# A change to a kernel

A Trainium2 kernel in raw Bass. Each change is traced through the code before it is run; then its result is given, and at the end why.

## The inputs

From the reference program:

~~~python
D_MODEL = 1024
BATCH = 1
SEQ = 1024
DEPTH = 2
DEC_BATCH = 8
DEC_SEQ = 8
PAST_LEN = 512
PAGE_SIZE = 128
N_EVEN = (DEPTH + 1) // 2
N_ODD = DEPTH // 2
N_HEADS = 8
HEAD_DIM = 64
N_KV_HEADS = 2
KV_GROUP = N_HEADS // N_KV_HEADS
D_ATTN = N_HEADS * HEAD_DIM
D_KV = N_KV_HEADS * HEAD_DIM
N_IDX_HEADS = 8
D_IDX = 64
TOPK_MAX = 256
Q_BLOCK = 128
ROPE_THETA = 10000.0
POOL_WINDOWS = (2, 4, 8, 16)
N_POOL_GROUPS = 4
D_POOL = D_MODEL // 2
D_POOL_GROUP = D_POOL // N_POOL_GROUPS
POOL_BUF = 15
D_IN_EVEN = D_ATTN + 2 * D_KV + N_IDX_HEADS * D_IDX + D_IDX + N_IDX_HEADS + D_POOL
D_OUT_EVEN = D_ATTN + D_POOL
D_SGU = D_MODEL
N_SGU_HEADS = 8
D_SGU_HEAD = D_SGU // N_SGU_HEADS
CHUNK = 128
D_FF = -(-8 * D_MODEL // (3 * 256)) * 256
EPS = 1e-6
kernel_name = 'hybrid_dsa_pool_gmlp_decode_step'
_drawn_inputs = setup_inputs
def setup_inputs(seed: int = 0) -> dict:
    key = jax.random.key(seed)
    ks = jax.random.split(key, 32)
    f32 = jnp.float32
    n_pages = PAST_LEN // PAGE_SIZE
    n_pool = (DEC_BATCH * n_pages * 5) // 4
    def nrm(k, shape, scale=1.0):
        return scale * jax.random.normal(k, shape, f32)
    def gain(k, shape):
        return 1.0 + 0.05 * jax.random.normal(k, shape, f32)
    page_table = jax.random.permutation(ks[6], n_pool)[:DEC_BATCH * n_pages].reshape(DEC_BATCH, n_pages).astype(jnp.int32)
    return {
        'x_prompt': nrm(ks[0], (BATCH, SEQ, D_MODEL)),
        'x_sample': nrm(ks[1], (DEC_BATCH, DEC_SEQ, D_MODEL)),
        'cache_k': nrm(ks[2], (N_EVEN, n_pool, PAGE_SIZE, N_KV_HEADS, HEAD_DIM)),
        'cache_v': nrm(ks[3], (N_EVEN, n_pool, PAGE_SIZE, N_KV_HEADS, HEAD_DIM)),
        'cache_idx_k': nrm(ks[4], (N_EVEN, n_pool, PAGE_SIZE, D_IDX)),
        'state_pool': nrm(ks[5], (N_EVEN, DEC_BATCH, POOL_BUF, D_POOL)),
        'page_table': page_table,
        'norm_mix_pre': gain(ks[7], (DEPTH, D_MODEL)),
        'norm_mix_post': gain(ks[8], (DEPTH, D_MODEL)),
        'norm_ffn_pre': gain(ks[9], (DEPTH, D_MODEL)),
        'norm_ffn_post': gain(ks[10], (DEPTH, D_MODEL)),
        'w_in_even': nrm(ks[11], (N_EVEN, D_MODEL, D_IN_EVEN), D_MODEL ** -0.5),
        'w_out_even': nrm(ks[12], (N_EVEN, D_OUT_EVEN, D_MODEL), D_OUT_EVEN ** -0.5),
        'w_pool_group': nrm(ks[13], (N_EVEN, N_POOL_GROUPS, D_POOL_GROUP, D_POOL_GROUP), D_POOL_GROUP ** -0.5),
        'pool_scale': gain(ks[14], (N_EVEN, D_POOL)),
        'w_in_odd': nrm(ks[15], (N_ODD, D_MODEL, 2 * D_SGU), D_MODEL ** -0.5),
        'sgu_norm_g': gain(ks[16], (N_ODD, D_SGU)),
        'sgu_norm_b': nrm(ks[17], (N_ODD, D_SGU), 0.02),
        'w_spatial': nrm(ks[18], (N_ODD, N_SGU_HEADS, CHUNK, CHUNK), CHUNK ** -0.5),
        'b_spatial': gain(ks[19], (N_ODD, N_SGU_HEADS, CHUNK)),
        'w_out_odd': nrm(ks[20], (N_ODD, D_SGU, D_MODEL), D_SGU ** -0.5),
        'w_ffn_gate_up': nrm(ks[21], (DEPTH, D_MODEL, 2 * D_FF), D_MODEL ** -0.5),
        'w_ffn_down': nrm(ks[22], (DEPTH, D_FF, D_MODEL), D_FF ** -0.5),
    }
def setup_inputs(seed=0):
    import zlib
    import numpy as np
    out = dict(_drawn_inputs(seed))
    spreads = {}
    factors = {'sgu_norm_b': 2.881}
    for name, (base, spread) in spreads.items():
        noise = np.random.default_rng([zlib.crc32(name.encode()), seed]).standard_normal(out[name].shape)
        drawn = base * np.exp(spread * noise) if base else spread * noise
        out[name] = __import__('jax').numpy.asarray(drawn.astype(out[name].dtype))
    for name, factor in factors.items():
        out[name] = (out[name] * factor).astype(out[name].dtype)
    return out
~~~

## The kernel

This version passes the check below. Parts that the changes do not touch are left out, as marked.

~~~python
from contextlib import ExitStack
import numpy as np
import concourse.bass as bass
from concourse import mybir
F32 = mybir.dt.float32
F32R = mybir.dt.float32r
BF16 = mybir.dt.bfloat16
I32 = mybir.dt.int32
ALU = mybir.AluOpType
ACT = mybir.ActivationFunctionType
AX = mybir.AxisListType
ds = bass.ds
P = 128
D = 1024
NB = D // P
SEQ = 1024
DB, DT = 8, 8
NS = DB * DT
PAST = 512
PAGE = 128
NPG = PAST // PAGE
HEADS, HD = 8, 64
FF = 2816
FH = FF // P // 2
# ... lines 25 to 33 left out
CHOSEN, INVALID, DUMMY, SPLITTER = -3.0e38, -1.0e38, -2.9e38, -2.0e38
MASK = 1.0e30
# ... lines 36 to 57 left out
    inv = np.zeros((P, 64))
# ... lines 59 to 70 left out
    half = HD // 2
# ... lines 72 to 78 left out
    def __init__(self, name, g, kt, iters, nd, free, layer=0, half=0):
        self.name, self.g, self.kt, self.iters, self.nd, self.free = name, g, kt, iters, nd, free
        self.layer, self.half = layer, half
# ... lines 82 to 86 left out
def phases():
    out = [Phase("in", 0, 8, 8, 2, "aa"), Phase("in", 1, 8, 8, 2, "aa")]
    def channel(g, layer):
        for h in range(2):
            out.append(Phase("gu", g, 8, FH, 2, "dd", layer, h))
            out.append(Phase("dn", g, FH, 4, 2, "aa" if h == 0 else "dd", layer, h))
# ... lines 93 to 104 left out
    for ph in out:
        ph.c0, ph.win = chunk, list(win)
        ph.base = {k: v for k, v in freed.items()}
        ph.prev = [(prev.free[p], freed[prev.free[p], p]) if prev else None for p in (0, 1)]
        ph.hb = FH * gus + 1
        gus += ph.name == "gu"
        ph.off = chunk % 2
# ... lines 112 to 116 left out
        ph.end = {k: v for k, v in freed.items()}
# ... lines 118 to 129 left out
def build_kernel(nc, ins, outs):
    ph_list = phases()
    by = {(q.name, q.g, q.layer, q.half): q for q in ph_list}
    def phase(name, g, layer=0, half=0):
        return by[name, g, layer, half]
    with ExitStack() as ctx:
        start = (nc.sbuf_base + 63) // 64 * 64
        cursor = [start]
        def place(name, shape, dt, at=None):
            size = 2 if dt == BF16 else 4
            n = size * int(np.prod(shape[1:]))
            if at is None:
                at = cursor[0]
                cursor[0] = (at + n + 31) // 32 * 32
                assert cursor[0] <= nc.sbuf_usable_end, (name, cursor[0], nc.sbuf_usable_end)
            return nc.alloc_sbuf_tensor_at(name, shape, dt, offset=at), at
        X, x_at = place("resid", [P, NB, T[1]], F32)
        AR, a_at = place("act_split", [P, 2, NB, T[1]], F32R)
        HR, h_at = place("hidden_split", [P, 2, FH, T[1]], F32R)
        Y, y_at = place("mixed", [P, NB, T[1]], F32)
        WR, _ = place("w_raw", [P, 2, FH * P], F32)
# ... lines 151 to 157 stand in the diff
        SA, sa_at = place("scores0", [P, 896], F32)
        SQ, sq_at = place("squares", [P, 2, T[1]], F32)
        TT, tt_at = place("temps", [P, 2, T[1]], F32)
        SS, _ = place("square_sums", [P, 5 * P], F32)
        RT, _ = place("root_rstd", [P, 2, 5], F32)
        CT, ct_at = place("constants", [P, NKEEP], F32)
        GC, _ = place("gains", [P, 84], F32)
        IDB, _ = place("ident_bf16", [P, P], BF16)
        MCB, _ = place("causal_bf16", [P, P], BF16)
        IWT, _ = place("idx_weights_t", [8, NS], F32)
        M8, _ = place("top8", [P, 5, 8], F32)
        NSUM, _ = place("square_totals", [P, 4], F32)
        MX, _ = place("row_stats", [P, 4, 16], F32)
        PGT, _ = place("pages", [1, DB * NPG], I32)
        T16, _ = place("first_windows", [P, 16], F32)
        ZERO, _ = place("zero_columns", [P, 16], F32)
        RB1, eb_at = place("root_of_input1", [P, T[1]], F32)
        EB, _ = place("spread_bf16", [NS, DB, NS], BF16, eb_at)
        def over(name, shape, dt, base, words):
            return place(name, shape, dt, base + 4 * words)[0]
# ... lines 178 to 212 left out
        R = [over("relu_short", [P, 2, 512], F32, h_at, 10624), over("relu", [P, 2, SEQ], F32, y_at, 0)]
        SQX = [over("squares_even", [P, 512], F32, sa_at, 0), over("squares_odd", [P, 512], F32, sb_at, 2816)]
        SQS = over("squares_sample", [P, NB, NS], F32, sb_at, 1664)
# ... lines 216 to 232 stand in the diff
        KTB = over("page_keys_t", [P, 2, PAST], F32, h_at, 512)
        PRS = over("probs_sample", [NS, 2, KCOL], F32, h_at, 1536)
        PTS = over("probs_sample_t", [P, 2, 5 * NS], F32, h_at, 2688)
        MKS = over("mask_sample", [NS, KCOL], BF16, h_at, 3328)
        ZN = over("z_rows", [P, 5, D], F32, h_at, 0)
# ... lines 238 to 248 left out
        PS = ctx.enter_context(nc.psum_tensor("psum", [P, 8, 512], F32))
# ... lines 250 to 252 left out
        x_dram = nc.dram_tensor("resid_spill", [P, NB, T[1]], F32, kind="Internal").ap()
# ... lines 254 to 260 left out
        def S(name):
            if name not in sems:
                sems[name] = ctx.enter_context(nc.semaphore(name))
            return sems[name]
# ... lines 265 to 305 left out
        def norm_at(g, s):
            return 2 + post_at(g, s)
# ... lines 308 to 336 left out
        GAIN_POST = ((G_MIX_POST, 0), (G_FFN_POST, 0), (G_MIX_POST, 1), (G_FFN_POST, 1))
        GAIN_PRE = ((G_FFN_PRE, 0), (G_MIX_PRE, 1), (G_FFN_PRE, 1))
# ... lines 339 to 351 left out
        def kbase(t, kv):
# ... lines 353 to 358 stand in the diff
            return PR_LONG[hh % RING // 4][:, hh % 4, :]
        def items(g):
            out = [("qk", 4 * g, h, 0) for h in range(4)]
            last, done = 4 * g + 3, None
            for t in range(4 * g, 4 * g + 4):
                for kv in range(2):
# ... lines 365 to 376 left out
                    done = ("o", t, kv, 0)
# ... lines 378 to 392 left out
        def _(sp):
# ... lines 394 to 440 left out
            def head(ph):
                load_chunk(ph, 0, ph.off)
                load_chunk(ph, 0, 1 - ph.off)
            def some(ph, first, last):
                for i in range(first, last):
                    load_chunk(ph, i, 0)
                    load_chunk(ph, i, 1)
            def rest(ph, first=1):
                with sp.Fori(first, ph.iters) as i:
                    load_chunk(ph, i, 0)
                    load_chunk(ph, i, 1)
# ... lines 452 to 529 left out
            def first_queries(g):
                if g == 0:
                    sp.wait_ge(S("rope_out"), 20)
                    for b in range(2):
                        sp.wait_ge(S(f"q_out{b}"), 64)
                else:
                    sp.wait_ge(S("h_lo"), 2 * FH + 1)
                sp.dma_start(QR[:], q_dram[g, :, :, 0:P]).then_inc(S("q_in"), 16)
            def next_queries(g, k):
                sp.wait_ge(S("qst_lo"), 2 * (4 * g + k))
                sp.dma_start(QR[:], q_dram[g, :, :, P * k:P * k + P]).then_inc(S("q_in"), 16)
            def attend(g):
# ... lines 542 to 544 left out
                else:
                    sp.wait_ge(S("w_used"), phase("gu", 0, 0, 1).c0 + 2 * FH)
# ... lines 547 to 550 left out
                if g:
                    key_value_pages(0)
                    sp.wait_ge(S("mk"), 6)
                    key_value_pages(1)
# ... lines 555 to 568 stand in the diff
                    sp.dma_start(x0_dram, X[:, :, 0:T[0]]).then_inc(S("x0_out"), 16)
                elif s == 1:
                    sp.dma_start(x0_dram, XH[:]).then_inc(S("x0_out"), 16)
                else:
                    for q in range(2):
                        sp.dma_start(x0_dram[:, 4 * q:4 * q + 4, :], XT[q][:]).then_inc(S("x0_out"), 16)
# ... lines 575 to 580 left out
            def spatial_weights(g):
                if g:
                    sp.wait_ge(S("w_used"), phase("dn", 0, 1, 1).c0 + 8)
# ... lines 584 to 611 left out
            def channel(g, layer, halves_=(0, 1)):
                for half in halves_:
                    for name in ("gu", "dn"):
                        q = phase(name, g, layer, half)
                        head(q)
                        rest(q)
            def gated(g):
# ... lines 619 to 642 left out
                for q in range(2):
                    sp.dma_start(XT[q][:], x0_dram[:, 4 * q:4 * q + 4, :]).then_inc(S("first_in"), 16)
# ... lines 645 to 653 left out
            rest(phase("out", 0))
            ph = phase("gu", 0, 0, 0)
            head(ph)
            some(ph, 1, 3)
            store_resid(0)
# ... lines 659 to 669 stand in the diff
            gated(0)
            ph = phase("gu", 1, 0, 0)
            head(ph)
            some(ph, 1, 7)
# ... lines 674 to 684 left out
            sp.wait_ge(S("w_used"), phase("gu", 0, 1, 1).c0 + 2 * FH)
# ... lines 686 to 702 left out
        def _(pe):
# ... lines 704 to 739 left out
            def first_pair(ph, split, m=None, pre=None, root_at=None):
# ... lines 741 to 769 left out
                first, second = ((WH, a_hi), (WL, a_hi)), ((WH, a_lo),)
# ... lines 771 to 842 left out
            def down(ph):
                def ready(k):
                    if k == 0:
                        pe.wait_ge(S("h_lo"), ph.hb - 1)
                    if k == FH - 1:
                        pe.wait_ge(S("h_lo"), ph.hb)
                with pe.Fori(0, ph.iters) as i:
                    chunk(ph, i, 0, h_hi, h_lo, ready)
                    chunk(ph, i, 1, h_hi, h_lo)
# ... lines 852 to 914 left out
            def in_stage(g):
                ph = phase("in", g)
                c0, off = 512 * g, ph.off
# ... lines 918 to 1053 left out
            def attend(g):
                for kind, t, z, kk in items(g):
                    kc = kbase(t, z) + kk
                    if kind == "qk":
                        h, hh, x = z, 8 * t + z, logits_bank(t, z)
                        n = P * (t + 1)
                        k = 1 if n <= 512 else 2
# ... lines 1061 to 1068 stand in the diff
                            for p in (0, 1):
                                pe.wait_ge(S(f"free_d{p}"), phase("dn", 0, 0, 1).end["d", p])
# ... lines 1071 to 1085 stand in the diff
                            pe.wait_ge(S("p_norm"), 8 * t + 4 * z + 4)
                        wait(pe, S("pt_lo"), kc - 1)
                        for j in range(4):
                            mm = pe.transpose(PS[:, 4 + kc % 2, P * j:P * j + P], probs(8 * t + 4 * z + j)[:, P * kk:P * kk + P], IDENT)
                        mm.then_inc(S("p_tr"), 1)
# ... lines 1091 to 1155 left out
            def gate(g):
# ... lines 1157 to 1173 left out
                def turn(k):
                    x = k % 2
                    _, lo, w = tiles(g)[k]
# ... lines 1177 to 1226 left out
            def turned_rows(src, k, bank, first, last):
                _, lo, w = tiles(1)[k]
# ... lines 1229 to 1238 left out
            def last_rows():
                ph, mp, q = phase("dn", 1, 1, 1), norm_at(1, 3), 8 * post_at(1, 3)
# ... lines 1241 to 1246 left out
                pe.wait_ge(S("sq_p"), 8 * mp + NB)
# ... lines 1248 to 1251 left out
                for k in range(1, 5):
# ... lines 1253 to 1256 left out
                    if k == 4:
                        pe.wait_ge(S("y_cp"), 14)
# ... lines 1259 to 1265 stand in the diff
                for n in range(NB):
                    mm = pe.transpose(PS[:, 4 + n // 4, P * (n % 4):P * (n % 4) + P], XG[:, n, P * k:P * k + P], IDENT)
# ... lines 1268 to 1346 left out
        def _(act):
# ... lines 1348 to 1351 left out
            def loop(ph, take, early=False, unrolled=0, aside=None):
                def body(i, last, made=False):
                    for p in (0, 1):
                        wait(act, S("w_used"), ph.c0 + 2 * i + p + 1)
                        if made and p == 0:
                            pass
                        elif not last:
                            hi_part(ph, i + 1, p)
                        elif ph.next:
                            hi_part(ph.next, 0, p)
                        take(i, p)
                        if aside and isinstance(i, int):
                            aside(2 * i + p)
                if early:
                    body(0, False, True)
                for i in range(unrolled):
                    body(i, i == ph.iters - 1)
                if unrolled == ph.iters:
                    return
                if aside:
                    aside(None)
                with act.Fori(1 if early else unrolled, ph.iters - 1) as i:
                    body(i, False)
                body(ph.iters - 1, True)
# ... lines 1376 to 1390 left out
            def hidden_block(g, s, n):
                m = 8 * pre_at(g, s)
                base, layer = GAIN_PRE[s]
# ... lines 1394 to 1552 left out
            def index_sample(q):
                b, step = divmod(q, 4)
                if step == 0:
                    act.wait_ge(S("ikt_ps"), b + 1)
                    wait(act, S("rel_mm"), b if b > 1 else 0)
                    act.activation(IKTB[b % 2][:], PS[:, 0, :], ACT.Copy).then_inc(S("ikt_cp"), 1)
# ... lines 1559 to 1562 left out
                    act.activation(flat(RN[:]), PS[0:NS, 2, :], ACT.Relu, scale=HD ** -0.5).then_inc(S("rs"), 1)
                if step == 3:
# ... lines 1565 to 1588 stand in the diff
                    act.wait_ge(S("qz0"), 2)
                src = QR[:, :, 0:NS].rearrange("p j (b t) -> p j b t", b=DB)
                dst = QZ[:].rearrange("p b (a j t) -> p a j b t", a=2, j=4)
                act.activation(dst[0:64, 0, j], src[0:64, j], ACT.Copy)
                ins_ = act.activation(dst[64:128, 1, j], src[64:128, j], ACT.Copy)
                if j == 3:
                    ins_.then_inc(S("qz"), 1)
            def attend(g):
                def exponentials(t, z):
                    hh = 8 * t + z
                    act.wait_ge(S("mx"), hh + 1)
                    if t % 4:
                        act.wait_ge(S("p_tr"), kbase(t - 1, z // 4) + t)
                    act.activation(cut(probs(hh)[:, 0:P * (t + 1)], t), logits(t, z), ACT.Exp,
                                   bias=MX[:, 0, hh % 16:hh % 16 + 1], scale=-1.0,
                                   accum_out=MX[:, 2, hh % 16:hh % 16 + 1]).then_inc(S("exp"), 1)
# ... lines 1605 to 1610 left out
                for kind, t, z, kk in items(g):
                    if late and (kind == "qk" or kind == "tr" and kk == 0):
                        exponentials(*late.pop())
                    if kind == "qk":
                        if z == 4 and t % 4 < 3:
                            queries(t + 1, 0)
# ... lines 1617 to 1624 stand in the diff
                        act.wait_ge(S("p_tr"), kc + 1)
                        wait(act, S("pv_mm"), kc - 1)
                        act.activation(PT[:, kc % 2, 0, :], PS[:, 4 + kc % 2, :], ACT.Copy).then_inc(S("pt_hi"), 1)
# ... lines 1628 to 1631 left out
                    elif kind == "o":
                        act.wait_ge(S("pv_mm"), kbase(t, z) + t + 1)
                        at = slice(P * (t - 4 * g), P * (t - 4 * g) + P)
                        act.activation(AR[64 * z:64 * z + 64, 0, 0:4, at],
                                       PS[64 * z:64 * z + 64, 6 + z, :].rearrange("p (j q) -> p j q", j=4), ACT.Copy).then_inc(S("o_hi"), 1)
# ... lines 1637 to 1664 left out
            def out_like(ph, mp, aside=None):
                g = ph.g
                def take(i, p):
                    n = 2 * i + p
                    wait(act, S("ss_p"), 7 * mp + n - 1)
                    act.activation(hv(SQ[:, p, 0:T[g]], g), lin(p, g), ACT.Square).then_inc(S("sq_p"), 1)
                    act.activation(hv(flat(Y[:, ds(n, 1), 0:T[g]]), g), lin(p, g), ACT.Copy).then_inc(S(f"free_a{p}"), 1)
                loop(ph, take, unrolled=ph.iters if aside else 0, aside=aside)
            def gate_up(ph, early=False, aside=None):
                g = ph.g
                def take(i, p):
# ... lines 1676 to 1678 left out
                    else:
                        wait(act, S("free_d1"), ph.base["d", 1] + i + 1)
# ... lines 1681 to 1687 stand in the diff
                def second(i, p):
                    n = 2 * i + p
                    wait(act, S(f"free_d{p}"), ph.base["d", p] + i + 1)
                    wait(act, S("ss_p"), 7 * mp + n - 1)
                    act.activation(SQ[:, p, 0:T[g]], flat(Y[:, ds(n, 1), 0:T[g]]), ACT.Square).then_inc(S("sq_p"), 1)
                def last(i, p):
                    n = 2 * i + p
                    second(i, p)
                    act.wait_ge(S("sq_p"), 8 * mp + n + 1)
                    dst = Y[:, n, 0:T[g]] if g else YG[:, n, :]
                    act.activation(dst, Y[:, n, 0:T[g]], ACT.Identity, scale=gain(G_FFN_POST, 1, n)).then_inc(S("x_t"), 1)
                if ph.half:
                    warm(ACT.Sqrt)
                if ph.half == 0 and (g, ph.layer) in ((1, 0), (0, 1)):
                    act.wait_ge(S("a_lo"), 8 * a_at_(*((0, 2) if g else (1, 1))) + 8)
                if ph.half and ph.layer == 0 and g:
                    act.wait_ge(S("ss_x"), 8 * hid(0, 2) + 8)
                if ph.half and ph.layer and g == 0:
                    act.wait_ge(S("ss_x"), 8 * hid(1, 1) + 8)
# ... lines 1707 to 1713 stand in the diff
                    return
                e = 0 if g == 0 else 1
                m = pre_at(g, s)
                base, layer = GAIN_PRE[s]
                for n in range(NB):
                    act.wait_ge(S("x_new"), 8 * m + n + 1)
                    act.activation(AR[:, 0, n, 0:T[g]], X[:, n, 0:T[g]], ACT.Identity, scale=gain(base, layer, n)).then_inc(S("a_hi"), 1)
                    act.activation(Y[:, n, 0:T[g]], X[:, n, 0:T[g]], ACT.Identity, scale=gain(base, layer, n)).then_inc(S("z_in"), 1)
# ... lines 1722 to 1727 left out
                    act.activation(odd_square(n, g) if n % 2 else even_square(n, g), X[:, n, 0:T[g]], ACT.Square).then_inc(S("sq_m"), 1)
# ... lines 1729 to 1849 left out
            def channel_aside(g, s):
                at = GU_AT[1 - g]
                def aside(c):
                    if c is None:
                        if (g, s) == (0, 2):
                            act.wait_ge(S("x0_out"), 64)
# ... lines 1856 to 1866 left out
            out_like(phase("out", 0), norm_at(0, 0))
            post(0, 0)
# ... lines 1869 to 1875 stand in the diff
            attend_sample()
            warm(ACT.Sqrt)
# ... lines 1878 to 1903 left out
        def _(pool):
# ... lines 1905 to 1907 left out
                pool.tensor_tensor(WL[:, p, 0:n], WR[:, p, 0:n], WH[:, p, 0:n].bitcast(F32), ALU.subtract).then_inc(S("w_lo"), 1)
            def loop(ph, aside=None):
                if aside:
                    for local in range(8):
                        if local < 6:
                            lo_part(ph, local // 2 + 1, local % 2)
                        else:
                            lo_part(ph.next, 0, local % 2)
                        aside(local)
                    return
                with pool.Fori(0, ph.iters - 1) as i:
                    lo_part(ph, i + 1, 0)
                    lo_part(ph, i + 1, 1)
                if ph.next:
                    lo_part(ph.next, 0, 0)
                    lo_part(ph.next, 0, 1)
# ... lines 1924 to 1983 left out
            def index(g):
                ph = phase("in", g)
                pool.wait_ge(S("rope_t2"), 10 * g + 10)
                pool.wait_ge(S("w_lo"), ph.c0 + 16)
                for u, t in zip(IDX_U[g], IDX_T[g]):
                    at = slice(P * (t - 4 * g), P * (t - 4 * g) + P)
                    for half in range(2):
                        r, o = slice(64 * half, 64 * half + 64), slice(64 - 64 * half, 128 - 64 * half)
                        pool.wait_ge(S("iq_hi"), 2 * u + half + 1)
                        pool.tensor_tensor(IQS[o, u % 2, 4 * half:4 * half + 4, :], IQ[r, :, at],
                                           IQS[r, u % 2, 4 * half:4 * half + 4, :].bitcast(F32), ALU.subtract).then_inc(S("iq_lo"), 1)
# ... lines 1995 to 1997 left out
                else:
# ... lines 1999 to 2030 stand in the diff
                    split_keys(0)
                    lo_part(phase("out", 0), 0, phase("in", 1).slot(14))
                for kind, t, z, kk in items(g):
                    if kind != "qk":
                        continue
                    hh = 8 * t + z
                    if t == 4 and z < 4:
                        continue
                    wait(pool, S("p_norm"), hh)
# ... lines 2040 to 2043 left out
                    pool.wait_ge(S("inv"), hh + 1)
                    pr = probs(hh)[:, 0:P * (t + 1)]
                    pool.tensor_tensor(pr, pr, MX[:, 3, hh % 16:hh % 16 + 1].to_broadcast([P, P * (t + 1)]), ALU.mult).then_inc(S("p_norm"), 1)
# ... lines 2047 to 2058 left out
            index(1)
            def channel(g, layer, aside=None):
# ... lines 2061 to 2067 stand in the diff
                    pool.memset(WS8[:], 0.0).then_inc(S("ws8_zero"), 1)
                    loop(phase("v", 1))
# ... lines 2070 to 2101 left out
        def _(dve):
# ... lines 2103 to 2319 left out
            def index(g):
# ... lines 2321 to 2330 left out
                for u, t in zip(IDX_U[g], IDX_T[g]):
# ... lines 2332 to 2336 left out
                    for h in range(8):
                        hh = 8 * u + h
# ... lines 2339 to 2369 left out
            def mask(t):
                if t >= 2:
                    if t < 4:
                        assert small_done[0] >= (2 * LOW - 1, SMALL)[t - 2]
# ... lines 2374 to 2383 stand in the diff
                    c = slice(hh % 16, hh % 16 + 1)
                    dve.reciprocal(MX[:, 3, c], MX[:, 2, c]).then_inc(S("inv"), 1)
                    if 32 <= hh < 36:
                        dve.wait_ge(S("inv"), hh + 1)
                        dve.wait_ge(S("p_norm"), hh)
                        pr = probs(hh)[:, 0:5 * P]
                        dve.tensor_scalar(pr, pr, MX[:, 3, c], None, ALU.mult).then_inc(S("p_norm"), 1)
                def keys_lo(kv):
# ... lines 2392 to 2405 stand in the diff
                    if kind == "tr" and kk == 0:
                        for q, _ in pending:
# ... lines 2408 to 2411 left out
                    if kind == "qk":
                        hh = 8 * t + z
                        dve.wait_ge(S("qk_mm"), hh + 1)
                        c = slice(hh % 16, hh % 16 + 1)
                        axes = AX.X if t < 4 else AX.XY
                        src = logits(t, z)
                        if t < 4:
                            src = src.rearrange("p c n -> p (c n)")
# ... lines 2420 to 2426 stand in the diff
                        if hh == 1:
                            keys_lo(1)
                        if hh == 3:
                            index_sample()
                    elif kind == "tr":
                        kc = kbase(t, z) + kk
# ... lines 2433 to 2439 stand in the diff
                    elif kind == "o":
                        dve.wait_ge(S("o_hi"), 2 * t + z + 1)
                        r = slice(64 * z, 64 * z + 64)
                        at = slice(P * (t - 4 * g), P * (t - 4 * g) + P)
                        dve.tensor_tensor(AR[r, 1, 0:4, at], PS[r, 6 + z, :].rearrange("p (j q) -> p j q", j=4),
                                          AR[r, 0, 0:4, at].bitcast(F32), ALU.subtract).then_inc(S("o_lo"), 1)
# ... lines 2446 to 2449 left out
            def attend_sample():
                for b in range(DB):
                    dve.wait_ge(S("qks_mm"), b + 1)
                    dve.tensor_reduce(MX[0:NS, 0, b:b + 1], PSF[0:NS, 1024 * (b % 2):1024 * (b % 2) + KCOL], AX.X, ALU.min).then_inc(S("mx"), 1)
# ... lines 2454 to 2467 left out
            def last_square(g, s):
                mp = norm_at(g, s)
                dve.wait_ge(S("sq_p"), 8 * mp + NB)
                dve.wait_ge(S("ss_p"), 7 * mp + 7)
                dve.tensor_tensor(SS[:, 0:T[g]], SS[:, 0:T[g]], SQ[:, 1, 0:T[g]], ALU.add).then_inc(S("ss_full"), 1)
            def hidden_update(g, s, n):
                q, m = 8 * post_at(g, s), 8 * pre_at(g, s)
                base, layer = GAIN_POST[s]
                if n == 0:
                    ph = post_phase(g, s)
                    dve.wait_ge(S("n_b"), spread_at("post", g, s) + 1)
# ... lines 2479 to 2489 stand in the diff
                dve.wait_ge(S("x_t"), q + n + 1)
                x = hv(x_home(g, s, n), g)
                dve.scalar_tensor_tensor(out=x, in0=scaled(g), scalar=gain(base, layer, n), in1=x,
# ... lines 2493 to 2501 left out
            def out_like(ph, g, s, rounds=None, aside=None):
                mp = norm_at(g, s)
# ... lines 2504 to 2558 left out
            def down(ph, s, rounds=None, first=None):
                g = ph.g
                if ph.half == 0:
                    if rounds:
                        for n in rounds:
                            for _ in range(n):
                                top_round(big, first)
                                first += 1
                    return
                mp, z = norm_at(g, s), z_at(g, s)
                dve.wait_ge(S("n_sum"), sums_before(g, s))
                sum_zero(z)
                def total(n, p):
                    wait(dve, S("w_used"), ph.c0 + n + 1)
                    y = hv(flat(Y[:, ds(n, 1), 0:T[g]]), g)
                    dve.tensor_tensor(y, lin(p, g), y, ALU.add).then_inc(S(f"free_d{p}"), 1)
                def both(i):
                    for p in (0, 1):
                        total(2 * i + p, p)
                        add_square(mp, 2 * i + p, p, g, z)
                if rounds:
                    for i in range(ph.iters - 1):
                        both(i)
# ... lines 2582 to 2587 stand in the diff
                total(NB - 2, 0)
                add_square(mp, NB - 2, 0, g, z)
                total(NB - 1, 1)
# ... lines 2591 to 2598 left out
            def post(g, s):
# ... lines 2600 to 2613 left out
                base, layer = GAIN_POST[s]
# ... lines 2615 to 2853 left out
~~~

## The check

Each version is built for the chip and then run in the instruction-level simulator with its race detector on. The run must end, and the outputs must be finite and agree with the reference within bounds. A version can fail by a data race, a semaphore race, a deadlock, NaN or inf, wrong values, a read of memory that it has not written, or a refusal by the build. The simulator fills memory that was never written with NaN and refuses most reads of bytes that still belong to an earlier tile. The race detector takes semaphore waits and drains, with what follows from them, as order. Queue order serves between TensorE's matmuls and transposes, except in the row-tile case below; on another engine it does not order a compute instruction's write after an earlier compute instruction's read, whatever the distance. It also counts as data races, when nothing orders them, two engines on one PSUM bank and 32-partition quadrant, reads included; two matmuls from different row tiles of one tiling mode into one bank and quadrant; and two Pool instructions in which different Q7 cores both read or both write the same 16 partitions, the cores being counted from each operand's start partition. A wait on an engine's compute instruction covers its earlier compute instructions. Most reads of SBUF or PSUM bytes last written under another tensor's name are refused, padding included.

## Change 1, to the kernel above

~~~diff
--- before.py
+++ after.py
@@ -151,7 +151,7 @@
         WH, _ = place("w_hi", [P, 2, FH * P], F32R)
         WL, _ = place("w_lo", [P, 2, FH * P], F32R)
         KT, kt_at = place("keys_t", [P, SEQ + NS], F32)
-        IKT, _ = place("idx_keys_t", [P, SEQ + NS], F32)
+        IKT, ikt_at = place("idx_keys_t", [P, SEQ + NS], F32)
         VN, _ = place("values", [P, 9, P], F32)
         IW, _ = place("idx_weights", [P, 9, 8], F32)
         SB, sb_at = place("scores1", [P, 3328 + KCOL + 8], F32)
@@ -216,17 +216,18 @@
         RN = over("relu_new", [NS, DB, NS], F32, a_at, 4096)
         MS = over("head_mix", [NS, DB, NS], F32, a_at, 5120)
         RS = over("relu_sample", [NS, 2, PAST], F32, a_at, 5632)
-        KS = over("keys_split", [P, 2, 2, SEQ], F32R, h_at, 0)
+        KS = [over("keys_split0", [P, 2, 2, SEQ], F32R, h_at, 0), over("keys_split1", [P, 2, 2, SEQ], F32R, x_at, 0)]
         VS = over("values_split", [P, 2, 8, P], F32R, h_at, 4096)
-        QST = over("queries_split", [P, 8, P], F32R, h_at, 6144)
+        QST = [over("queries_split0", [P, 8, P], F32R, h_at, 6144), over("queries_split1", [P, 8, P], F32R, ikt_at, 0)]
         PT = over("probs_t", [P, 2, 2, 512], F32R, h_at, 7168)
-        MK = over("mask", [P, 2, SEQ], BF16, h_at, 9216)
+        MK = [over("mask_even", [P, SEQ], BF16, h_at, 9216), over("mask_odd", [P, SEQ], BF16, h_at, 9728)]
+        MK_LONG = over("mask_even_long", [P, SEQ], BF16, x_at, 4096)
         QR = over("queries_tile", [P, 4, P], F32, tt_at, 0)
         PR_SHORT = over("probs_short", [P, RING, 512], F32, y_at, 0)
-        PR_LONG = [over("probs_long_a", [P, 4, SEQ], F32, y_at, 0), over("probs_long_b", [P, 4, SEQ], F32, x_at, 0)]
+        PR_LONG = [over("probs_long_a", [P, 4, SEQ], F32, h_at, 0), over("probs_long_b", [P, 4, SEQ], F32, y_at, 0)]
         KP, VP = [], []
         for q, (kat, vat) in enumerate((((h_at, 10240), (h_at, 11264)), ((sb_at, 0), (sb_at, 1024)),
-                                        ((sb_at, 2048), (sq_at, 0)), ((y_at, 2048), (y_at, 3072)))):
+                                        ((sb_at, 2048), (sq_at, 0)), ((x_at, 0), (x_at, 1024)))):
             KP.append(over(f"key_pages{q}", [P, PGRP, P], F32, *kat))
             VP.append(over(f"value_pages{q}", [P, PGRP, P], F32, *vat))
         QZ = over("queries_sample", [P, DB, NS], F32, h_at, 0)
@@ -353,6 +354,8 @@
             return sum(2 * (u + 1) for u in range(t)) + kv * (t + 1)
         LOW = P * 3 // 8 - TOPK_P // 8
         SMALL = LOW + TOPK_P // 8
+        def mask_of(t):
+            return MK_LONG if t in (4, 6) else MK[t % 2]
         def probs(hh):
             if hh < 32:
                 return PR_SHORT[:, hh % RING, :]
@@ -555,14 +558,14 @@
                     sp.wait_ge(S("qst_lo"), 16)
                     sp.dma_start(QR[:, :, 0:NS], q_dram[1, :, :, 512:T[1]]).then_inc(S("q_in"), 16)
                     key_value_pages(2)
-                    sp.wait_ge(S("p_tr"), kbase(7, 1))
+                    sp.wait_ge(S("qk_mm"), 64)
                     key_value_pages(3)
-                    sp.wait_ge(S("p_tr"), kbase(8, 0))
-                    sp.dma_start(X[:], x_dram).then_inc(S("first_in"), 16)
                     sp.wait_ge(S("pv_mm"), kbase(8, 0))
                     sp.dma_start(XH[:], x0_dram).then_inc(S("first_in"), 16)
                     sp.wait_ge(S("pvs_mm"), 2)
                     sp.dma_start(YH[:], y0_dram).then_inc(S("first_in"), 16)
+                    sp.wait_ge(S("pvs_mm"), DB)
+                    sp.dma_start(X[:], x_dram).then_inc(S("second_in"), 16)
             def store_resid(s):
                 sp.wait_ge(S("x_new"), 8 * pre_at(0, s) + 8)
                 if s == 0:
@@ -659,11 +662,16 @@
             rest(ph, 3)
             head(phase("dn", 0, 0, 0))
             rest(phase("dn", 0, 0, 0))
-            channel(0, 0, (1,))
+            head(phase("gu", 0, 0, 1))
+            rest(phase("gu", 0, 0, 1))
+            ph = phase("dn", 0, 0, 1)
+            head(ph)
+            some(ph, 1, 2)
+            first_queries(1)
+            rest(ph, 2)
             store_mixed(((0, 4), (4, 6)))
             head(phase("out", 1))
             store_mixed(((6, 7), (7, 8)))
-            first_queries(1)
             next_queries(1, 1)
             attend(1)
             rest(phase("out", 1))
@@ -1061,8 +1069,6 @@
                         w = n // k
                         if t == 4 * g and h % 4 == 0:
                             pe.wait_ge(S("ks_lo"), 4 * g + h // 2 + 2)
-                        if t == 5 and h % 4 == 0:
-                            pe.wait_ge(S("ks_lo"), 8 + h // 2 + 2)
                         pe.wait_ge(S("qst_lo"), 2 * t + h // 4 + 1)
                         wait(pe, S("exp"), hh - 3 if 1 <= t < 4 and hh >= 10 else hh - 1)
                         if g and t == 4 and h < 2:
@@ -1071,15 +1077,15 @@
                         if t >= 2:
                             pe.wait_ge(S("mk"), t - 1)
                             for b in range(k):
-                                pe.matmul(PS[:, x + b, 0:w], IDB[:], MK[:, t % 2, b * w:b * w + w], start=True, stop=False)
+                                pe.matmul(PS[:, x + b, 0:w], IDB[:], mask_of(t)[:, b * w:b * w + w], start=True, stop=False)
                         for part in range(2):
                             for b in range(k):
-                                mm = pe.matmul(PS[:, x + b, 0:w], QST[:, h, :], KS[:, h // 4, part, b * w:b * w + w],
+                                mm = pe.matmul(PS[:, x + b, 0:w], QST[g][:, h, :], KS[g][:, h // 4, part, b * w:b * w + w],
                                                start=t < 2 and part == 0, stop=t >= 2 and part == 1)
                         if t < 2:
                             mm = pe.matmul(PS[:, x, P * t:P * t + P], IDB[:], MCB[:], start=False, stop=True)
                         mm.then_inc(S("qk_mm"), 1)
-                        if g and t == 4 and z == 1:
+                        if g and t == 4 and z == 3:
                             hidden_post(0, 1)
                     elif kind == "tr":
                         if kk == 0:
@@ -1259,7 +1265,7 @@
                     turned_rows(Y, k, LAST_BANK[k], 0, NB).then_inc(S("y_ps"), 1)
             def first_resid(k):
                 if k == 0:
-                    pe.wait_ge(S("first_in"), 96)
+                    pe.wait_ge(S("first_in"), 80)
                     pe.wait_ge(S("rb"), pre_at(1, 1) + 1)
                 else:
                     pe.wait_ge(S("y_cp"), 2 * k - 1)
@@ -1565,24 +1571,31 @@
                     act.wait_ge(S("rel_mm"), b + 2)
                     wait(act, S("mix_mm"), b if b > 1 else 0)
                     act.activation(RS[:, b % 2, :], PS[0:NS, 2, :], ACT.Relu, scale=HD ** -0.5).then_inc(S("rs"), 1)
+            def keys(g, kv):
+                n = 512 * (g + 1)
+                for r in range(2):
+                    act.activation(KS[g][64 * r:64 * r + 64, kv, 0, 0:n], KT[64 * kv:64 * kv + 64, 0:n], ACT.Copy).then_inc(S("ks_hi"), 1)
+            def keys_aside(c):
+                if c == 0:
+                    act.wait_ge(S("x0_out"), 16)
+                if c in (0, 1):
+                    keys(1, c)
+                if c in (3, 4):
+                    queries(4, c - 3)
             def split_keys(g):
-                n = 512 * (g + 1)
                 if g:
                     act.wait_ge(S("w_used"), phase("dn", 0, 0, 1).c0 + 8)
                 else:
                     act.wait_ge(S("iqz"), 2)
-                for kv in range(2):
-                    for r in range(2):
-                        act.activation(KS[64 * r:64 * r + 64, kv, 0, 0:n], KT[64 * kv:64 * kv + 64, 0:n], ACT.Copy).then_inc(S("ks_hi"), 1)
-                    if g:
-                        queries(4, kv)
+                    keys(0, 0)
+                    keys(0, 1)
                 act.activation(VS[:, 0, 0:4 * (g + 1), :], VN[:, 0:4 * (g + 1), :], ACT.Copy).then_inc(S("ks_hi"), 1)
             def queries(t, half):
                 r = slice(64 * half, 64 * half + 64)
                 act.wait_ge(S("q_in"), 16 * (t + 1))
                 if t:
                     act.wait_ge(S("qk_mm"), 8 * (t - 1) + 4 * half + 4)
-                act.activation(QST[r, 4 * half:4 * half + 4, :], QR[r, :, :], ACT.Copy).then_inc(S("qst_hi"), 1)
+                act.activation(QST[t // 4][r, 4 * half:4 * half + 4, :], QR[r, :, :], ACT.Copy).then_inc(S("qst_hi"), 1)
             def heads_of_sample(j):
                 if j == 0:
                     act.wait_ge(S("q_in"), 16 * 9)
@@ -1617,8 +1630,7 @@
                         if z == 0 and t % 4 > 0:
                             queries(t, 1)
                         late = [(t, z)]
-                        if g and t == 4 and z == 0:
-                            act.wait_ge(S("x0_out"), 16)
+                        if g and t == 4 and z == 4:
                             act.wait_ge(S("y0_out"), 64)
                     elif kind == "tr":
                         kc = kbase(t, z) + kk
@@ -1681,7 +1693,7 @@
                         act.activation(flat(HR[:, 0, ds(i, 1), 0:T[g]]), TT[:, 1, 0:T[g]], ACT.Copy).then_inc(S("h_hi"), 1)
                 warm(ACT.Silu)
                 loop(ph, take, early, GU_PAIRS[g] if aside else 0, aside)
-            def down(ph, mp):
+            def down(ph, mp, aside=None):
                 g = ph.g
                 def first(i, p):
                     act.activation(hv(flat(Y[:, ds(2 * i + p, 1), 0:T[g]]), g), lin(p, g), ACT.Copy).then_inc(S(f"free_a{p}"), 1)
@@ -1707,7 +1719,7 @@
                 if ph.layer and ph.half:
                     loop(ph, last, unrolled=ph.iters)
                 else:
-                    loop(ph, second if ph.half else first)
+                    loop(ph, second if ph.half else first, unrolled=ph.iters if aside else 0, aside=aside)
             def post(g, s):
                 root(r_at("post", g, s), g)
                 if s == 3:
@@ -1869,7 +1881,7 @@
             gate_up(phase("gu", 0, 0, 0), True)
             down(phase("dn", 0, 0, 0), norm_at(0, 1))
             gate_up(phase("gu", 0, 0, 1))
-            down(phase("dn", 0, 0, 1), norm_at(0, 1))
+            down(phase("dn", 0, 0, 1), norm_at(0, 1), keys_aside)
             split_keys(1)
             warm(ACT.Exp)
             attend(1)
@@ -1999,32 +2011,28 @@
                     queries(0, 0)
                     queries(0, 1)
             def split_keys(g):
-                n = 512 * (g + 1)
-                if g:
-                    pool.wait_ge(S("w_lo"), phase("out", g).c0 + 2)
-                    for kv in range(2):
-                        keys_lo(kv, slice(0, 5 * P), 4 + 2 * kv)
-                        queries(4, kv)
                 pool.wait_ge(S("ks_hi"), 5 * g + 5)
                 pool.tensor_tensor(VS[:, 1, 0:4 * (g + 1), :], VN[:, 0:4 * (g + 1), :], VS[:, 0, 0:4 * (g + 1), :].bitcast(F32),
                                    ALU.subtract).then_inc(S("vs_lo"), 1)
                 pool.wait_ge(S("vs_lo"), g + 1)
-                if g:
-                    keys_lo(0, slice(5 * P, n), 8)
-                    pool.wait_ge(S("p_norm"), 36)
-                    keys_lo(1, slice(5 * P, n), 10)
-            def keys_lo(kv, columns, done):
+            def keys_lo(kv):
                 src = slice(64 * kv, 64 * kv + 64)
                 pool.wait_ge(S("ks_hi"), 5 + 2 * kv + 2)
                 for r in range(2):
-                    pool.tensor_tensor(KS[64 * r:64 * r + 64, kv, 1, columns], KT[src, columns],
-                                       KS[src, kv, 0, columns].bitcast(F32), ALU.subtract).then_inc(S("ks_lo"), 1)
-                    pool.wait_ge(S("ks_lo"), done + r + 1)
+                    pool.tensor_tensor(KS[1][64 * r:64 * r + 64, kv, 1, :], KT[src, 0:SEQ],
+                                       KS[1][src, kv, 0, :].bitcast(F32), ALU.subtract).then_inc(S("ks_lo"), 1)
+                    pool.wait_ge(S("ks_lo"), 4 + 2 * kv + r + 1)
+            def keys_aside(c):
+                pool.wait_ge(S("w_lo"), phase("dn", 0, 0, 1).c0 + c + 3)
+                if c in (1, 3):
+                    keys_lo(c // 2)
+                if c in (4, 5):
+                    queries(4, c - 4)
             def queries(t, half):
                 r, o = slice(64 * half, 64 * half + 64), slice(64 - 64 * half, 128 - 64 * half)
                 pool.wait_ge(S("qst_hi"), 2 * t + half + 1)
-                pool.tensor_tensor(QST[o, 4 * half:4 * half + 4, :], QR[r, :, :],
-                                   QST[r, 4 * half:4 * half + 4, :].bitcast(F32), ALU.subtract).then_inc(S("qst_lo"), 1)
+                pool.tensor_tensor(QST[t // 4][o, 4 * half:4 * half + 4, :], QR[r, :, :],
+                                   QST[t // 4][r, 4 * half:4 * half + 4, :].bitcast(F32), ALU.subtract).then_inc(S("qst_lo"), 1)
                 pool.wait_ge(S("qst_lo"), 2 * t + half + 1)
             def attend(g):
                 if g == 0:
@@ -2061,7 +2069,7 @@
                 gated_loop(phase("gu", g, layer, 0), aside)
                 loop(phase("dn", g, layer, 0))
                 gated_loop(phase("gu", g, layer, 1))
-                loop(phase("dn", g, layer, 1))
+                loop(phase("dn", g, layer, 1), None if g or layer else keys_aside)
             def gated(g):
                 if g:
                     pool.wait_ge(S("w_used"), phase("dn", 0, 1, 1).c0 + 8)
@@ -2374,10 +2382,11 @@
                         dve.wait_ge(S("top"), 2 * small_done[0])
                     if t == 4:
                         dve.wait_ge(S("top"), 2 * (SMALL + 17 + 32))
-                    if t >= 4:
+                        dve.wait_ge(S("x0_out"), 16)
+                    if t > 4:
                         dve.wait_ge(S("qk_mm"), 8 * (t - 1))
                     src, cmp = (score(2)[:, ::-1], ALU.is_le) if t == 2 else (score(t), ALU.is_gt)
-                    dve.tensor_scalar(MK[:, t % 2, 0:P * (t + 1)], src, SPLITTER, MASK, cmp, ALU.mult).then_inc(S("mk"), 1)
+                    dve.tensor_scalar(mask_of(t)[:, 0:P * (t + 1)], src, SPLITTER, MASK, cmp, ALU.mult).then_inc(S("mk"), 1)
             def attend(g):
                 def invert(hh):
                     dve.wait_ge(S("exp"), hh + 1)
@@ -2392,14 +2401,13 @@
                     src = slice(64 * kv, 64 * kv + 64)
                     dve.wait_ge(S("ks_hi"), 2 * kv + 2)
                     for r in range(2):
-                        dve.tensor_tensor(KS[64 * r:64 * r + 64, kv, 1, 0:512], KT[src, 0:512],
-                                          KS[src, kv, 0, 0:512].bitcast(F32), ALU.subtract).then_inc(S("ks_lo"), 1)
+                        dve.tensor_tensor(KS[0][64 * r:64 * r + 64, kv, 1, 0:512], KT[src, 0:512],
+                                          KS[0][src, kv, 0, 0:512].bitcast(F32), ALU.subtract).then_inc(S("ks_lo"), 1)
                 if g == 0:
                     small(1)
                     keys_lo(0)
                 else:
                     dve.wait_ge(S("w_used"), phase("dn", 0, 0, 1).c0 + 8)
-                    mask(4)
                 pending, step = [], 0
                 LAG = 2
                 for kind, t, z, kk in items(g):
@@ -2420,7 +2428,7 @@
                         dve.tensor_reduce(MX[:, 0, c], src, axes, ALU.min).then_inc(S("mx"), 1)
                         if z == 4 and t % 4 < 3:
                             mask(t + 1)
-                        if hh == 33:
+                        if hh == 35:
                             dve.wait_ge(S("n_sum"), r_at("post", 0, 1) + 1)
                             dve.tensor_copy(NSUM[:], PS[:, 7, 0:8].rearrange("p (k a) -> p k a", a=2)[:, :, 0]).then_inc(S("ns_cp"), 1)
                         pending.append((hh, step))
@@ -2433,7 +2441,7 @@
                         dve.wait_ge(S("pt_hi"), kc + 1)
                         dve.tensor_tensor(PT[:, kc % 2, 1, :], PS[:, 4 + kc % 2, :], PT[:, kc % 2, 0, :].bitcast(F32), ALU.subtract).then_inc(S("pt_lo"), 1)
                         if (t, z, kk) == (7, 1, 1):
-                            dve.wait_ge(S("qk_mm"), 64)
+                            dve.wait_ge(S("p_tr"), kbase(7, 1))
                             dve.memset(QZ[:], 0.0).then_inc(S("qz0"), 1)
                         if (t, z, kk) == (7, 1, 5):
                             dve.tensor_scalar(MKS[:], SCS[:, 0:KCOL], SPLITTER, MASK, ALU.is_gt, ALU.mult).then_inc(S("mks"), 1)
@@ -2479,11 +2487,11 @@
                     for p in (0, 1):
                         dve.wait_ge(S(f"free_{ph.free[p]}{p}"), ph.end[ph.free[p], p])
                     if (g, s) == (1, 0):
-                        dve.wait_ge(S("first_in"), 48)
+                        dve.wait_ge(S("second_in"), 16)
                     if (g, s) == (0, 1):
-                        dve.wait_ge(S("first_in"), 48)
+                        dve.wait_ge(S("first_in"), 32)
                     if (g, s) == (0, 2):
-                        dve.wait_ge(S("first_in"), 80)
+                        dve.wait_ge(S("first_in"), 64)
                 else:
                     dve.wait_ge(S("x_new"), m + n)
                 dve.tensor_tensor(scaled(g), hv(y_home(g, s, n), g), hv(spread(g), g), ALU.mult).then_inc(S("x_t"), 1)
@@ -2582,6 +2590,7 @@
                         for _ in range(rounds[i]):
                             top_round(big, first)
                             first += 1
+                    mask(4)
                 else:
                     with dve.Fori(0, ph.iters - 1) as i:
                         both(i)
~~~

### Trace

1. The hunks, in order:
 - IKT's address is kept. KS becomes a pair (h 0, x 0) and QST a pair (h 6144, IKT). MK splits, and MK_LONG sits at x 4096. PR_LONG moves to h and y, group 3 of the pages to x. `mask_of` is new.
 - SP: pages 3 wait on `qk_mm` 64. X loads last, on `second_in`. `first_queries(1)` moves inside dn(0,0,1).
 - PE: the `ks_lo` wait of t=5 goes, list operands are indexed, `hidden_post` moves from z 1 to z 3, and `first_in` 96 becomes 80.
 - ACT: `keys`, `keys_aside`, `split_keys`, `queries`, the `x0_out`/`y0_out` waits, and `down` with an aside.
 - Pool: `keys_lo` and `queries` run in the dn loop.
 - DVE: `mask(4)` moves into `down`, waits change, `hidden_post`'s copy moves to hh 35, QZ waits on `p_tr`, and the `first_in` constants drop.

2. Sizes in words. T[1] is 512+64=576, so X and Y have 8*576=4608 and HR 2*11*576=12672. KS[1] is 2*2*1024=4096 at x 0, and MK_LONG is 1024 bf16 = 512 words at 4096, ending exactly at 4608. QST[1] is 8*128=1024 inside IKT's 1088, so the 64 sample columns of IKT keep their bytes. PR_LONG takes 0 to 4096 in h and in y. The masks end at h 10240, where key pages 0 begin. Everything fits, and no new cursor space is taken.

3. Is X dead when ACT writes KS[1] in dn(0,0,1)? `keys_aside(0)` waits `x0_out` 16, the completion of `store_resid(0)`, which itself waited all 8 `x_new`. ACT's own reads of X (the `a_hi` and `z_in` copies, and Square) come before work whose results the later `w_used` waits need, since PE multiplies AR and the gate needs the root. The second residual read goes through XH. The wait orders it.

4. `ks_hi` counts: group 0 gives 2+2+1=5, `keys(1,0)` 7, `keys(1,1)` 9, VS 10. Pool waits 5+2*0+2=7, then 9, and `split_keys(1)` waits 5*1+5=10. `ks_lo`: DVE makes 4, Pool 5, 6, 7, 8, with self waits 4+2kv+r+1. PE's waits are 4+0+2=6 at h=0 and 4+2+2=8 at h=4. Full 1024 columns are now done before 8, so the removed t=5 wait guarded nothing left.

5. Can Pool's and ACT's asides block each other? dn has 4 iterations, 8 chunks. Pool at local 1 wants `ks_hi` 7, which ACT gives at c=0 after `w_used` c0+1 and `hi_part` of chunk 2; chunk 3's hi part precedes ACT's c=1. Pool's local 3 wants 9, from ACT's c=1. Pool's c=4 wants `qst_hi` 9, from ACT's c=3, which waits `q_in` 80. SP has loaded chunks 0 to 3 and then issues `first_queries(1)` after `h_lo` 23, reached when the gate half ends. Chunks 4 to 7 follow in `rest(ph, 2)`. No cycle appears. The self wait `w_lo` c0+c+3 equals the parts issued by then (two earlier plus c+1), and at c=7 it is c0+10.

6. Pool cores: keys and queries shift partitions by 64, so different cores touch the same 16. Each aside first waits all `w_lo`, each `keys_lo` piece waits its own `ks_lo`, and `queries` waits `qst_lo`. The Trainium skill says consecutive Pool instructions are no barrier between cores; these semaphore waits are what it asks for. The removed `w_lo` wait in `split_keys(1)` is replaced by c=7, and VS keeps partitions aligned anyway.

7. QST[1] over IKT: PE read `idx_keys_t` columns below 1024 in `in_stage`. ACT's `queries(4, .)` waits `qk_mm` 28 and 32, later PE instructions, which covers them. QST[1] is written in full, hi halves by ACT and lo halves by Pool, before `qst_lo` 9 and 10.

8. QR lies in TT. The DMA now runs during dn, after `h_lo` 23, when the gate temporaries are finished; the printed dn code uses SQ, SS and Y only.

9. `qst_lo` 10 now arrives in mid-dn, and formerly it implied dn was over. Does SP then load pages 0 into HR (h 10240) too early? SP first runs `store_mixed(((6, 7), (7, 8)))`, which stores the last Y rows. Its wait is left out, but those rows exist only after `total(NB - 1, 1)` read the last dn result. That ordering covers PE's reads of HR.

10. `mask(4)` runs after three trips of `both` and their rounds. It waits `top` 2*(SMALL+17+32), DVE's own count. The old place held only a `w_used` wait between, and the printed tail of `down` has no further rounds, so the count should be reached. `x0_out` 16 frees x 4096. `mk` becomes 3, as PE wants at t=4. Later, `mask(6)` waits `qk_mm` 40 before rewriting MK_LONG; `mask(5)` waits 32, `mask(7)` 48. All close.

11. Probabilities: hh 32 to 35 go to h 0, after ACT's `w_used` c0+8. hh 36 goes to y. The `y0_out` 64 wait is at item z=4, and exponentials of (4,4) are issued at the next item, after it. ACT's own Square reads of Y are ordered through `mx` 37, since DVE waited `n_sum` at hh 35. `hidden_post` at z 3 and the copy at hh 35 match, before kv 1 uses bank 7: its transposes need `p_norm` 40, hence later inversions by DVE.

12. QZ now overlays PR_LONG's first part. DVE waits `p_tr` kbase(7,1)=56+8=64, all transposes of (7,0). MKS, at h 3328, is later on DVE. Pages 3 at x wait all 64 `qk_mm`, the last reads of KS[1]. X loads after `pvs_mm` 8, and the count 2 for group 0 (two batches) agrees with one per batch, so group 3 is finished. No printed sample work needs SP beyond that point.

13. `first_in` now runs XH 16, YH 32, XT 64, last 80; the consumers' values 32, 64, 80 agree, and (1,0) uses `second_in` 16. No printed wait still uses the old counts.

14. Nothing found fails. The riskiest access is the early KS[1] write over X, closed by `act.wait_ge(S("x0_out"), 16)`. Residual doubt lies in unprinted users of X, TT or `first_in`. The forecast is a pass.

Verdict before the run: it passes the check (chance of passing: 77 in 100).

### Result

The version passed the check. It also gave the right result on a Trainium2 chip.

## Why change 1 passed

A near version failed with a data race:

~~~text
RaceCondition: Single-core race (core 0)
WRITE(key_pages3_143) without proper synchronization with prior op WRITE(probs_long_b_136) which is Pool instruction #286, but this WRITE is only synchronized with Pool instructions through #283. The current op is SDMA packets on HWDGE queue of SP (qSPDynamicHW) engines 0,1,2,3,4,5,6,7,8,9,10,11,12,13,14,15 (#385 on engine 0).
Prior Instruction I-15164 :  PL TensorTensor wait:S[inv]>=63 out=[dt.float32@probs_long_b_136_set+2048:[[4096, 128], [1, 1024]]] in=[dt.float32@probs_long_b_136_set+2048:[[4096, 128], [1, 1024]], dt.float32@row_stats_73_set+62:[[64, 128], [0, 1024]]] op=AluOpType.mult  update:S[p_norm]++1
[cut]
~~~

From that version to this one (the hunks that bear on the fault; 2 others are left out):

~~~diff
--- before.py
+++ after.py
@@ -228,5 +228,5 @@
         KP, VP = [], []
         for q, (kat, vat) in enumerate((((h_at, 10240), (h_at, 11264)), ((sb_at, 0), (sb_at, 1024)),
-                                        ((sb_at, 2048), (sq_at, 0)), ((y_at, 2048), (y_at, 3072)))):
+                                        ((sb_at, 2048), (sq_at, 0)), ((x_at, 0), (x_at, 1024)))):
             KP.append(over(f"key_pages{q}", [P, PGRP, P], F32, *kat))
             VP.append(over(f"value_pages{q}", [P, PGRP, P], F32, *vat))
@@ -559,12 +559,12 @@
                     sp.dma_start(QR[:, :, 0:NS], q_dram[1, :, :, 512:T[1]]).then_inc(S("q_in"), 16)
                     key_value_pages(2)
-                    sp.wait_ge(S("p_tr"), kbase(7, 1))
+                    sp.wait_ge(S("qk_mm"), 64)
                     key_value_pages(3)
-                    sp.wait_ge(S("qk_mm"), 64)
-                    sp.dma_start(X[:], x_dram).then_inc(S("first_in"), 16)
                     sp.wait_ge(S("pv_mm"), kbase(8, 0))
                     sp.dma_start(XH[:], x0_dram).then_inc(S("first_in"), 16)
                     sp.wait_ge(S("pvs_mm"), 2)
                     sp.dma_start(YH[:], y0_dram).then_inc(S("first_in"), 16)
+                    sp.wait_ge(S("pvs_mm"), DB)
+                    sp.dma_start(X[:], x_dram).then_inc(S("second_in"), 16)
             def store_resid(s):
                 sp.wait_ge(S("x_new"), 8 * pre_at(0, s) + 8)
~~~

The weakest place is the last page group. `PR_LONG` now puts `probs_long_b` at y 0 to 4096, so the old home of group 3, `((y_at, 2048), (y_at, 3072))`, falls on its slots 2 and 3.

The near version kept that home behind `sp.wait_ge(S("p_tr"), kbase(7, 1))`. kbase(7, 1) is 56+8=64, the transposes of (7,0). Those waited only `p_norm` 60, so heads through 59 were normalized. The message names the Pool multiply waiting `inv`>=63, head 62, writing at +2048, slot 2: Pool is synchronized through #283, the write is #286. The message applies the check's printed data-race rule: nothing orders the two writes.

Here group 3 sits at x 0 and x 1024, 2048 words over `KS[1]`. Its last readers are the logits matmuls, and `sp.wait_ge(S("qk_mm"), 64)` covers all of them. The DMA engines hold no order with Pool or TensorE otherwise; the Trainium skill's DMA page puts any such wait on the issuing sequencer.

The residual reload over the same bytes then moves behind `sp.wait_ge(S("pvs_mm"), DB)` and onto `second_in`, and the `first_in` counts drop by 16.

In the kernel before the change `probs_long_b` was in x, so pages at y 2048 met `probs_long_a`, which `p_tr` 64 did cover.

The trace in hindsight. Step 12 decided it: "Pages 3 at x wait all 64 `qk_mm`, the last reads of KS[1]", with the X load after `pvs_mm` 8. Step 13's counts 16, 32, 64, 80 agree with the consumers.



Step 12 did not set the old page home against the new `probs_long_b`, which is where the near version broke. Step 9 rested on the unprinted wait in `store_mixed`. Step 10's "should be reached" for `top` leaned on left-out rounds, and step 3 and step 8 on printed users of X and TT only. In the simulator the pass settles these doubts and step 14's about unprinted users. The chip run gave the right result.

To carry over. When a buffer moves onto new bytes, check every DMA destination still overlaying those bytes: a wait that counts readers of the old occupant may say nothing about writers of the new one.
